# A change to a kernel

A Trainium2 kernel in Tile. Each change is traced through the code before it is run; then its result is given, and at the end why.

## The inputs

From the reference program:

~~~python
D_MODEL = 1024
BATCH = 1
SEQ = 512
DEPTH = 1
DEC_BATCH = 8
DEC_SEQ = 4
PAST_LEN = 2048
PAGE_SIZE = 128
RET_HEADS = 4
RET_DK = 128
RET_DV = 256
RET_CHUNK = 128
MLA_HEADS = 8
MLA_Q_LORA = 384
MLA_KV_LORA = 256
MLA_D_NOPE = 128
MLA_D_ROPE = 64
MLA_D_V = 128
MLA_Q_BLOCK = 128
N_MEM = 256
X_HEADS = 4
X_HD = 64
N_BRANCH = 3
D_FF = -(-8 * D_MODEL // (3 * 256)) * 256
ROPE_BASE = 10000.0
RMS_EPS = 1e-6
IN_SIZES = (RET_HEADS * RET_DK, RET_HEADS * RET_DK, RET_HEADS * RET_DV, RET_HEADS * RET_DV,
            MLA_Q_LORA, MLA_KV_LORA, MLA_D_ROPE, X_HEADS * X_HD, N_BRANCH * D_MODEL)
D_IN = (2 * RET_HEADS * RET_DK + 2 * RET_HEADS * RET_DV + MLA_Q_LORA + MLA_KV_LORA
        + MLA_D_ROPE + X_HEADS * X_HD + N_BRANCH * D_MODEL)
kernel_name = 'hybrid_retention_mla_memory_decoder_step'
~~~

The reference program's inputs, by name, type and shape:

~~~text
x_prompt: float32 [1, 512, 1024]
x_sample: float32 [8, 4, 1024]
mem_prompt: float32 [1, 256, 1024]
cache_ckv: float32 [1, 160, 128, 256]
cache_kpe: float32 [1, 160, 128, 64]
page_table: int32 [8, 16]
state_ret: float32 [1, 8, 4, 128, 256]
cache_mem_k: float32 [1, 8, 256, 4, 64]
cache_mem_v: float32 [1, 8, 256, 4, 64]
norm_mix_pre: float32 [1, 1024]
norm_mix_post: float32 [1, 1024]
norm_ffn_pre: float32 [1, 1024]
norm_ffn_post: float32 [1, 1024]
norm_mem: float32 [1, 1024]
norm_q_lat: float32 [1, 384]
norm_kv_lat: float32 [1, 256]
w_in: float32 [1, 1024, 7104]
w_uq: float32 [1, 384, 1536]
w_uk: float32 [1, 8, 256, 128]
w_uv: float32 [1, 8, 256, 128]
w_mem_k: float32 [1, 1024, 256]
w_mem_v: float32 [1, 1024, 256]
w_ret_o: float32 [1, 1024, 1024]
w_mla_o: float32 [1, 1024, 1024]
w_x_o: float32 [1, 256, 1024]
w_out: float32 [1, 1024, 1024]
w_ffn_gate: float32 [1, 1024, 2816]
w_ffn_up: float32 [1, 1024, 2816]
w_ffn_down: float32 [1, 2816, 1024]
~~~

## The kernel

This version passes the check below. Parts that the changes do not touch are left out, as marked.

~~~python
import numpy as np
from contextlib import ExitStack, nullcontext
import concourse.bass as bass
import concourse.tile as tile
from concourse import mybir
from concourse._compat import with_exitstack
F32 = mybir.dt.float32
F32R = mybir.dt.float32r
BF16 = mybir.dt.bfloat16
I32 = mybir.dt.int32
U32 = mybir.dt.uint32
AF = mybir.ActivationFunctionType
ALU = mybir.AluOpType
AX = mybir.AxisListType
PSUM = bass.MemoryType.PSUM
D = 1024
NP, NS, NT = 512, 32, 544
HALF = 272
HALVES = ((0, HALF), (HALF, NT))
RH, DK, DV = 4, 128, 256
MH, QL, KVL, DR = 8, 384, 256, 64
DB, DS, PAST, PG = 8, 4, 2048, 128
XH, XD, NM = 4, 64, 256
DFF = 2816
NF = DFF // 128
EPS = 1e-6
MSCALE = float((128 + 64) ** -0.5)
XSCALE = float(XD ** -0.5)
NEG = -1e30
G_PRE, G_POST, G_FPRE, G_FPOST, G_MEM, G_Q, G_KV = 0, 8, 16, 24, 32, 40, 43
T_RQ, T_RK, T_RV, T_RG, T_CQ, T_CKV, T_KPE, T_XQ, T_G = 0, 4, 8, 16, 24, 27, 29, 30, 32
def _lg():
    return np.log1p(-np.exp2(np.float32(-5.0) - np.arange(RH, dtype=np.float32))).astype(np.float32)
GAM128 = [float(np.exp(np.float32(128.0) * g)) for g in _lg()]
GAM4 = [float(np.exp(np.float32(4.0) * g)) for g in _lg()]
def host_constants():
    f = np.float32
    pos = np.concatenate([np.arange(NP), np.tile(PAST + np.arange(DS), DB)]).astype(f)
    def rope_tab(half):
        inv = np.power(10000.0, (-np.arange(half, dtype=f) / f(half)).astype(np.float64)).astype(f)
        ang = (pos[None, :] * inv[:, None]).astype(np.float64)
        c, s = np.cos(ang).astype(f), np.sin(ang).astype(f)
        rep = 128 // (2 * half)
        return np.tile(np.concatenate([c, c]), (rep, 1)), np.tile(np.concatenate([s, -s]), (rep, 1))
    cr, sr = rope_tab(64)
# ... lines 46 to 51 left out
    qdec = np.tile(np.stack([np.exp((i + 1) * g) for g in lg])[None], (128, 1, 1)).astype(f)
# ... lines 53 to 56 left out
    kdecs[:] = np.tile(np.stack([np.exp((3 - t) * g) * ks for g in lg], 1), (4, 1))
    same = (bt[:, None] // 4) == (bt[None, :] // 4)
    dt_ = t[None, :] - t[:, None]
    decs = np.zeros((128, RH, 32), f)
    decs[:] = np.tile(np.stack([np.where(same & (dt_ >= 0), np.exp(np.maximum(dt_, 0) * g), 0) * ks for g in lg], 1), (4, 1, 1))
    bmask = np.zeros((128, DB), f)
    bmask[:96] = np.tile((bt[:, None] // 4) == np.arange(8)[None, :], (3, 1))
# ... lines 64 to 72 left out
C_CM, C_DEC, C_QDEC, C_DECS, C_KDEC, C_KDECS, C_BM, C_SM, C_END = np.cumsum(
    [0, 128, 512, 512, 128, 4, 4, 8, 16]).tolist()
def blocks(w):
    k, n = w.shape
    return np.ascontiguousarray(w.reshape(k // 128, 128, n // 128, 128).transpose(2, 1, 0, 3)).reshape(n // 128, 128, k)
def host_layout(x_prompt, x_sample, mem_prompt, cache_ckv, cache_kpe, page_table, state_ret,
# ... lines 79 to 104 left out
    n["w_ukT"] = c(uk.reshape(2, 4, 256, 128).transpose(0, 3, 1, 2)).reshape(2, 128, 1024)
    pair = lambda a: a.reshape(4, 2, 2, 128, 128).transpose(0, 3, 2, 1, 4).reshape(4, 128, 512)
    n["w_ukv"] = c(np.concatenate([pair(uk), pair(w_uv[0])], 2))
    n["w_mk"] = blocks(w_mem_k[0])
    n["w_mv"] = c(w_mem_v[0].reshape(2, 4, 128, 256).transpose(0, 2, 1, 3)).reshape(2, 128, 1024)
# ... lines 110 to 112 left out
    n["w_out"] = blocks(w_out[0])
    n["w_fg"] = blocks(w_ffn_gate[0])
    n["w_fu"] = blocks(w_ffn_up[0])
    n["w_fd"] = blocks(w_ffn_down[0])
    n["tabs"], n["small"], n["ident"], n["pidx"] = host_constants()
    return n
OUTS = {"yT": (D, NT), "ckvT": (KVL, NT), "kpeT": (DR, NT), "ret_p": (RH, DK, DV),
# ... lines 120 to 126 left out
    kp, kv = cs(r["kpeT"])
    return (yp.reshape(1, NP, D), ys.reshape(DB, DS, D),
            cp.reshape(1, 1, NP, KVL), kp.reshape(1, 1, NP, DR),
            cv.reshape(1, DB, DS, KVL), kv.reshape(1, DB, DS, DR),
            r["ret_p"].reshape(1, 1, RH, DK, DV),
            c(r["ret_s"].reshape(RH, DK, DB, DV).transpose(2, 0, 1, 3)).reshape(1, DB, RH, DK, DV),
            c(r["mkT"].T).reshape(1, 1, NM, XH, XD), r["mv"].reshape(1, 1, NM, XH, XD))
@with_exitstack
def step(ctx: ExitStack, tc: tile.TileContext, I, O):
    nc = tc.nc
    V, S, G, PE, SY = nc.vector, nc.scalar, nc.gpsimd, nc.tensor, nc.sync
    live = []
    halfs = (slice(0, 64), slice(64, 128))
    AB = [4]
    SQB = [3]
    NA, FB = 4, 31
    WQ = [SY]
    RB = [5, 5, 4]
    def pool(name, side="left", bufs=1, **kw):
        live.append(tc.alloc_tile_pool(name=name, bufs=bufs, side=side, reuse_waits="tile", **kw))
        return live[-1]
    def free(*ps):
        for p in ps:
            live.remove(p)
            p.release()
    cst = pool("cst")
    ring = pool("ring")
    mm = pool("mm", space=PSUM)
    mmx = pool("mmx", space=PSUM)
    MX = [1, 0]
    def mm_tile(name):
        MX[1] += 1
        if MX[1] % (2 + MX[0]) < MX[0]:
            return mmx.tile([128, 512], F32, tag="mmx", name=name, bufs=MX[0])
        return mm.tile([128, 512], F32, tag="mm", name=name, bufs=2)
    def f32(ap):
        return ap.bitcast(F32)
    def wraw(src, n):
        raw = ring.tile([128, 512], F32, tag="wr", name="wr", bufs=RB[0])[:, :n]
        WQ[0].dma_start(raw, src)
        return raw
    def wload(src, n, lo=V):
        raw = wraw(src, n)
        wh = ring.tile([128, 512], F32R, tag="wh", name="wh", bufs=RB[1])[:, :n]
        wl = ring.tile([128, 512], F32R, tag="wl", name="wl", bufs=RB[2])[:, :n]
        S.copy(wh, raw)
        lo.tensor_tensor(wl, raw, f32(wh), op=ALU.subtract)
        return wh, wl
    def wk(src, lo=V):
        n = src.shape[1]
        return [(*wload(src[:, c:min(c + 512, n)], min(512, n - c), lo), 0, min(512, n - c) // 128) for c in range(0, n, 512)]
    done = []
    def dense(ws, xh, xl, evac, halves=HALVES, ps=None):
        if ps is None:
            ps = [mm_tile("mm") for _ in halves]
        nk = sum(k for _, _, _, k in ws)
        for p, (s, e) in zip(ps, halves):
            i = 0
            for wh, wl, off, kc in ws:
                for k in range(kc):
                    a = wh[:, off + 128 * k:off + 128 * k + 128]
                    b = wl[:, off + 128 * k:off + 128 * k + 128]
                    PE.matmul(p[:, :e - s], lhsT=a, rhs=xh[i][:, s:e], start=i == 0, stop=False)
                    PE.matmul(p[:, :e - s], lhsT=a, rhs=xl[i][:, s:e], start=False, stop=False)
                    done.append(PE.matmul(p[:, :e - s], lhsT=b, rhs=xh[i][:, s:e], start=False, stop=i == nk - 1))
                    i += 1
        for p, (s, e) in zip(ps, halves):
            evac(p[:, :e - s], s, e)
    def split(x, hi, lo):
        S.copy(hi, x)
        V.tensor_tensor(lo, x, f32(hi), op=ALU.subtract)
    def rsqrt(ss, n, width, out, mult=1.0):
        p = ss.shape[0]
        v = cst.tile([128, 8], F32, tag="rs_v", name="rs_v", bufs=4)[:p, :n]
        y = cst.tile([128, 8], F32, tag="rs_y", name="rs_y", bufs=4)[:p, :n]
        t = cst.tile([128, 8], F32, tag="rs_t", name="rs_t", bufs=4)[:p, :n]
        k = cst.tile([128, 8], I32, tag="rs_k", name="rs_k", bufs=4)[:p, :n]
        V.tensor_scalar(v, ss, mult / width, mult * EPS, op0=ALU.mult, op1=ALU.add)
        V.tensor_scalar(k, v.bitcast(I32), 1, None, op0=ALU.logical_shift_right)
        V.tensor_scalar(y.bitcast(I32), k, -1.0, float(0x5F3759DF), op0=ALU.mult, op1=ALU.add)
        for it in range(3):
            V.tensor_tensor(t, y, y, op=ALU.mult)
            V.scalar_tensor_tensor(t, t, -0.5, v, op0=ALU.mult, op1=ALU.mult)
            V.scalar_tensor_tensor(out if it == 2 else y, t, 1.5, y, op0=ALU.add, op1=ALU.mult)
    def together(first, loads):
        for d in loads:
            tc.add_manual_dep(first.ins, d.ins.name,
                              mybir.DependencyInfo(mybir.DependencyClass.Sync, mybir.DependencyReason.DATA), reason="together")
    ident = cst.tile([128, 128], F32, tag="ident", name="ident")
    gains = cst.tile([128, 45], F32, tag="gains", name="gains")
    ones = cst.tile([128, 1], F32, tag="ones", name="ones")
    SY.dma_start(gains, I["gains"])
    V.memset(ones, 1.0)
    def gain(c):
        return gains[:, c:c + 1]
    def col_stats(at, sq, halves, width, out=None, r=None, r0=None, tag="at", bufs=None):
        bl = []
        for i, (s, e) in enumerate(halves):
            o = s
            while o < e:
                c = min(128, e - o)
                st = min(o, halves[-1][1] - 128)
                bl.append((st, o - st, o - s, c, i))
                o += c
        ps = at.tile([128, 512], F32, tag=tag, name="st", bufs=bufs or AB[0])
        for j, b in enumerate(bl):
            for i, q in enumerate(sq):
                PE.matmul(ps[:, j:j + 1], lhsT=q[:, b[0]:b[0] + 128], rhs=ones, start=i == 0, stop=i == len(sq) - 1)
        nb = len(bl)
        if r is None:
            r = cst.tile([128, 8], F32, tag="rs_r", name="rs_r", bufs=4)
        if r0 is None:
            rsqrt(ps[:, :nb], nb, width, r[:, :nb])
        else:
            f = cst.tile([128, 8], F32, tag="rs_f", name="rs_f", bufs=2)
            V.tensor_tensor(f[:, :nb], ps[:, :nb], r0[:, :nb], op=ALU.mult)
            V.tensor_tensor(f[:, :nb], f[:, :nb], r0[:, :nb], op=ALU.mult)
            rsqrt(f[:, :nb], nb, width, r[:, :nb])
            V.tensor_tensor(r[:, :nb], r[:, :nb], r0[:, :nb], op=ALU.mult)
        pbs = []
        for i, (s, e) in enumerate(halves):
            pb = at.tile([128, 512], F32, tag=tag, name="sb", bufs=bufs or AB[0])
            for j, (_, r0, o, c, h) in enumerate(bl):
                if h == i:
                    PE.matmul(pb[:, o:o + c], lhsT=r[:, j:j + 1].to_broadcast([128, 128]),
                              rhs=ident[:, r0:r0 + c], start=True, stop=True)
            pbs.append(pb[:, :e - s])
            if out is not None:
                (S.copy if i else V.tensor_copy)(out[:, s:e], pb[:, :e - s])
        return r, pbs
    big = pool("big")
    latp = pool("latp")
    small = latp.tile([128, C_END], F32, tag="small", name="small")
    def slot(name, dt=F32):
        return big.tile([128, NT], dt, tag="big", name=name, bufs=41)
    xp = pool("xp", "right")
    at = pool("at0", "right", space=PSUM)
    AB[0] = 2
    def at_tile(name):
        return at.tile([128, 512], F32, tag="at", name=name, bufs=AB[0])
    def sq_tile(name):
        return at.tile([128, 512], F32, tag="sq", name=name, bufs=SQB[0])
    first = {}
    cqw = []
    uh, ul = [], []
    xs = slot("xs")
    for k in range(8):
        x = xp.tile([128, NT], F32, tag="x", name="x", bufs=8)
        SY.dma_start(x, I["xT"][128 * k:128 * k + 128, :])
        h = slot("uh", F32R)
        l = slot("ul", F32R)
        V.tensor_scalar(h, x, gain(G_PRE + k), None, op0=ALU.mult)
        V.scalar_tensor_tensor(l, x, gain(G_PRE + k), f32(h), op0=ALU.mult, op1=ALU.subtract)
        if k == 0:
            S.square(xs, x)
        else:
            sq = xp.tile([128, NT], F32, tag="sq", name="sq", bufs=7)
            S.square(sq, x)
            G.tensor_tensor(xs, xs, sq, op=ALU.add)
        uh.append(h)
        ul.append(l)
        if k < 2:
            cqw.append(wload(I["w_in"][T_CQ][:, 512 * k:512 * k + 512], 512))
            first[T_CQ] = [(*w, 0, 4) for w in cqw]
        if k == 3:
            first[T_CQ + 1] = wk(I["w_in"][T_CQ + 1], G)
    SY.dma_start(ident, I["ident"])
    first[T_CQ + 2] = wk(I["w_in"][T_CQ + 2], G)
    tabs = latp.tile([128, 2, NT], F32, tag="tabs", name="tabs")
    cosP, sinP = tabs[:, 0, :], tabs[:, 1, :]
    rtab = [slot("rtab") for _ in range(2)]
    R1 = slot("R1")
    r1 = cst.tile([128, 8], F32, tag="r1", name="r1")
    def slot512(name, dt=F32):
        return slot(name, dt)[:, :512]
    free(xp)
    keep = pool("keep", "right")
    mk = keep.tile([128, 2, NM], F32, tag="mk", name="mk")
    mv = keep.tile([128, 2, NM], F32, tag="mv", name="mv")
    qla = keep.tile([128, 2, DB, MH, DS], F32, tag="qla", name="qla")
    qpz = [keep.tile([128, DB, MH // 2, 2, DS], F32, tag="qpz", name="qpz", bufs=2) for _ in range(2)]
    retp = pool("retp", "right")
    def w_in(t, evac, ps=None):
        dense(first.pop(t) if t in first else wk(I["w_in"][t]), uh, ul, evac, ps=ps)
    def tmp_tile(name, tag):
        return retp.tile([128, HALF], F32, tag=tag, name=name, bufs=2)
    def rope_evac(cos, sin, quarter, dst):
        def evac(p, s, e):
            n = e - s
            a = tmp_tile("rp_a", "rp_a")
            b = tmp_tile("rp_b", "rp_b")
            for o in range(0, 128, 2 * quarter):
                lo, hi = slice(o, o + quarter), slice(o + quarter, o + 2 * quarter)
                V.tensor_tensor(b[lo, :n], p[hi, :], sin[hi, s:e], op=ALU.mult)
                V.tensor_tensor(b[hi, :n], p[lo, :], sin[lo, s:e], op=ALU.mult)
            V.tensor_tensor(a[:, :n], p, cos[:, s:e], op=ALU.mult)
            G.tensor_tensor(dst[:, s:e], a[:, :n], b[:, :n], op=ALU.add)
        return evac
    def scale_evac(dst):
        def evac(p, s, e):
            V.tensor_tensor(dst[:, s:e], p, R1[:, s:e], op=ALU.mult)
        return evac
    cqh = [latp.tile([128, NP], F32R, tag="cqh", name="cqh", bufs=3) for _ in range(3)]
    cql = [latp.tile([128, NP], F32R, tag="cql", name="cql", bufs=3) for _ in range(3)]
    cqS = latp.tile([128, 3, NS], F32, tag="cqS", name="cqS")
    ckh = [latp.tile([128, NP], F32R, tag="ckh", name="ckh", bufs=2) for _ in range(2)]
    ckl = [latp.tile([128, NP], F32R, tag="ckl", name="ckl", bufs=2) for _ in range(2)]
    ckS = latp.tile([128, 2, NS], F32, tag="ckS", name="ckS")
    kpS = latp.tile([128, NS], F32, tag="kpS", name="kpS")
    kph = latp.tile([128, NP], F32R, tag="kph", name="kph")
    kpz = [latp.tile([128, NP], F32R, tag="kpz", name="kpz", bufs=2) for _ in range(2)]
    def latent_project(t0, n):
        raw, ss = [], slot("lss")
        for i in range(n):
            r_ = slot("lraw")
            sq = ss if i == 0 else slot("lsq")
            def evac(p, s, e):
                S.copy(r_[:, s:e], p)
                S.square(sq[:, s:e], p)
            w_in(t0 + i, evac, [sq_tile("mm"), sq_tile("mm")] if t0 + i == T_CQ + 1 else None)
# ... lines 347 to 350 left out
    def latent_stats(ss, width):
        rb = slot("lrb")
        col_stats(at, [ss], HALVES, width, rb, None, r1)
        return rb
    def latent_norm(raw, rb, g0, done):
        for i, x in enumerate(raw):
            V.scalar_tensor_tensor(x, x, gain(g0 + i), rb, op0=ALU.mult, op1=ALU.mult)
            done(i, x)
    def cq_done(i, x):
        split(x[:, :NP], cqh[i], cql[i])
        G.tensor_copy(cqS[:, i, :], x[:, NP:])
    def ckv_done(i, x):
        SY.dma_start(O["ckvT"][128 * i:128 * i + 128, :], x)
        split(x[:, :NP], ckh[i], ckl[i])
        G.tensor_copy(ckS[:, i, :], x[:, NP:])
# ... lines 366 to 375 left out
        G.tensor_tensor(rtab[j], rtab[j], R1, op=ALU.mult)
# ... lines 377 to 392 left out
    def sample_q(c2, j):
        w = [slot("wuq")[:, :384] for _ in range(2)]
        for i in range(2):
            SY.dma_start(w[i], I["w_uq"][2 * c2 + i][:, 384 * j:384 * j + 384])
        pq = sq_tile("pq")
        for k in range(3):
            for i in range(2):
                r = 32 * (2 * c2 + i)
                PE.matmul(pq[r:r + 32, :128], lhsT=cqS[:, k, :], rhs=w[i][:, 128 * k:128 * k + 128],
                          start=k == 0, stop=k == 2, tile_position=(0, r))
        rows = slice(64 * c2, 64 * c2 + 64)
        S.copy(qts[rows, 128 * j:128 * j + 128], pq[rows, :128])
    def sample_t():
        pq = sq_tile("pqT")
        for j in range(3):
            PE.transpose(pq[:, 128 * j:128 * j + 128], qts[:, 128 * j:128 * j + 128], ident)
        S.copy(qn.rearrange("p (c j) t -> p j c t", j=2), pq[:, :256].rearrange("p (j c t) -> p j c t", j=2, c=4))
        S.copy(qp.rearrange("p c t -> p (c t)"), pq[:, 256:384])
    def sample_pe():
        ra = retp.tile([128, 4, NS], F32, tag="ra", name="ra")
        rb = retp.tile([128, 4, NS], F32, tag="rb", name="rb")
# ... lines 414 to 418 left out
        G.tensor_tensor(qp, ra, rb, op=ALU.add)
# ... lines 420 to 442 left out
    at = pool("at1", "right", space=PSUM)
    AB[0], SQB[0] = 4, 1
    oh, ol = [], []
    sgS = retp.tile([128, RH, 2, NS], F32, tag="sgS", name="sgS")
    orS = retp.tile([128, DV], F32, tag="orS", name="orS")
    qm = retp.tile([128, RH, 288], F32, tag="qm", name="qm")
    G.memset(qm, 0.0)
    sm = retp.tile([128, NS], F32, tag="sm", name="sm")
    vtS = retp.tile([128, DV], F32, tag="vtS", name="vtS")
    kst, vst = [], []
    NEW = slice(96, 128)
# ... lines 454 to 473 left out
    def memory_kv(mrb, mr):
        for n in range(2):
            def evac(p, s, e):
                V.tensor_tensor(mk[:, n], p, mrb, op=ALU.mult)
            dense(wk(I["w_mk"][n]), mnh, mnl, evac, ((0, NM),))
# ... lines 479 to 493 left out
    def silu_evac(dst):
        def evac(p, s, e):
            z = tmp_tile("z", "rp_a")
            t = tmp_tile("zt", "rp_b")
            n = e - s
            V.tensor_tensor(z[:, :n], p, R1[:, s:e], op=ALU.mult)
            S.activation(t[:, :n], z[:, :n], AF.Tanh, scale=0.5)
            V.scalar_tensor_tensor(dst[:, s:e], t[:, :n], 1.0, z[:, :n], op0=ALU.add, op1=ALU.mult)
        return evac
    def gate_evac(dst):
        def evac(p, s, e):
            z = tmp_tile("gz", "rp_a")[:, :e - s]
            V.tensor_tensor(z, p, R1[:, s:e], op=ALU.mult)
            S.activation(dst[:, s:e], z, AF.Tanh, scale=0.5)
        return evac
    gA = []
    SH = (1, 2)
    def step_(h):
        if h in SH and steps:
            steps.pop(0)()
# ... lines 514 to 537 left out
        for b2 in range(DB // 2):
# ... lines 539 to 565 left out
    for h in range(RH):
        oh += [slot("oh", F32R) for _ in range(2)]
        ol += [slot("ol", F32R) for _ in range(2)]
        qT = retp.tile([128, NT], F32, tag="qT", name="qT", bufs=2)
        kT = retp.tile([128, NT], F32, tag="kT", name="kT", bufs=2)
# ... lines 571 to 573 left out
        vT = [retp.tile([128, NT], F32, tag="vT", name="vT", bufs=2) for _ in range(2)]
# ... lines 575 to 596 left out
        kd = retp.tile([128, 4, 128], F32, tag="kd", name="kd")
        S.mul(kd, pk, small[:, C_KDEC + h:C_KDEC + h + 1])
        vt = retp.tile([128, 4, DV], F32, tag="vt", name="vt")
# ... lines 600 to 606 left out
        kst.append(retp.tile([96, 128], F32R, tag="kst", name="kst", bufs=4))
        vst.append(retp.tile([96, DV], F32R, tag="vst", name="vst", bufs=4))
# ... lines 609 to 612 left out
        for c2 in range(2):
            pu = at_tile("pu").rearrange("p (c e) -> p c e", c=2)
            for c in range(2):
                cc = 2 * c2 + c
                PE.matmul(pu[:, c, :], lhsT=kd[:, cc, :], rhs=vt[:, cc, :], start=True, stop=True)
                s_ = retp.tile([128, DV], F32, tag="state", name="state", bufs=4)
# ... lines 619 to 624 left out
        ssq = retp.tile([128, 4], F32, tag="ssq", name="ssq", bufs=2)
        rr = retp.tile([128, 4], F32, tag="rr", name="rr", bufs=2)
        on = retp.tile([128, 4, DV], F32, tag="on", name="on", bufs=1)
# ... lines 628 to 640 left out
        sg = [retp.tile([128, NT], F32, tag="sg", name="sg", bufs=2) for _ in range(2)]
# ... lines 642 to 659 left out
    ssqS = retp.tile([128, 1], F32, tag="ssqS", name="ssqS")
    rrS = retp.tile([128, 1], F32, tag="rrS", name="rrS")
    onS = retp.tile([128, DV], F32, tag="onS", name="onS")
    S.activation(onS, orS, AF.Square, accum_out=ssqS)
    rsqrt(ssqS, 1, DV, rrS, 4.0)
    V.tensor_scalar(onS, orS, rrS, None, op0=ALU.mult)
# ... lines 666 to 668 left out
    ogS = retp.tile([128, 2, RH, NS], F32, tag="ogS", name="ogS")
# ... lines 670 to 674 left out
    at = pool("at1", "right", space=PSUM)
    sa = pool("sa", "right", space=PSUM)
    AB[0] = 2
    def sa_tile(name):
        return sa.tile([128, 512], F32, tag="sa", name=name, bufs=3)
    gp = pool("gp", "right")
    def gate_evac(dst):
        def evac(p, s, e):
            z = gp.tile([128, HALF], F32, tag="gz", name="gz", bufs=2)[:, :e - s]
            V.tensor_tensor(z, p, R1[:, s:e], op=ALU.mult)
            S.activation(dst[:, s:e], z, AF.Tanh, scale=0.5)
        return evac
    acc, gB = [], []
    gts_a = list(gA)
    def gate_a():
        t = gp.tile([128, NT], F32, tag="gt", name="gt", bufs=2)
        w_in(T_G + len(gts_a), gate_evac(t))
        gts_a.append(t)
    def branch_a(n):
        t = gts_a[n]
        a = slot("acc")
        def evac(p, s, e):
            V.scalar_tensor_tensor(a[:, s:e], t[:, s:e], 1.0, p, op0=ALU.add, op1=ALU.mult)
        dense(wk(I["w_ret_o"][n]), oh, ol, evac)
        acc.append(a)
# ... lines 700 to 705 left out
    pidx = smp.tile([128, 2], I32, tag="pidx", name="pidx")
    SY.dma_start(pidx, I["pidx"])
    ptk = smp.tile([128, DB * 16], I32, tag="ptk", name="ptk")
    SY.dma_start(ptk, I["ptab"].rearrange("b g -> (b g)").unsqueeze(0).to_broadcast([128, DB * 16]))
    ixk = smp.tile([128, DB * 16], U32, tag="ixk", name="ixk")
    ixv = smp.tile([128, DB * 8], U32, tag="ixv", name="ixv")
    V.tensor_scalar(ixk, ptk, 128.0, None, op0=ALU.mult)
# ... lines 713 to 719 left out
    olT = smp.tile([128, 2, MH, DB, DS], F32, tag="olT", name="olT")
    omS = latp.tile([128, MH, NS], F32, tag="omS", name="omS")
    paged = []
    def gate_b(n):
        t = slot("gB")
        w_in(T_G + 8 + n, gate_evac(t))
        gB.append(t)
# ... lines 727 to 730 left out
        units.append(lambda n=n: branch_a(n))
    gts = [None] * 8
    def gate_c(n):
        t = gts[n] = slot("gc") if n in (0, 1, 7) else xtp.tile([128, NT], F32, tag="gc", name="gc", bufs=5)
        w_in(T_G + 16 + n, gate_evac(t))
# ... lines 736 to 740 left out
    def deal(lead, size):
        need = ahead + int(share * blocks_[0])
        blocks_[0] += size
        while len(done) < need:
            units.pop(0)()
        if need > ahead:
            tc.add_manual_dep(lead.ins, done[need - 1].ins.name,
                              mybir.DependencyInfo(mybir.DependencyClass.NoSync, mybir.DependencyReason.SCHED_ONLY), reason="dealt")
    for g in range(2):
# ... lines 750 to 752 left out
        cn = smS.tile([16, KVL], F32, tag="cn", name="cn")
        S.copy(cn, pn[:16, :KVL])
        sc = smS.tile([128, PAST + 16], F32, tag="sc", name="sc", bufs=1)
        mx = smS.tile([128, 5], F32, tag="mx", name="mx", bufs=2)
        for c2 in range(4):
            ps = sa_tile("ps_sc")
            for c in range(2):
                kt, loads = [], []
                for b in range(4):
                    k_ = smS.tile([128, 2, 320], F32, tag="kt", name="kt", bufs=12)
# ... lines 763 to 799 left out
        nm = smS.tile([128, 3], F32, tag="nm", name="nm", bufs=2)
        V.reduce_max(nm[:, 0:1], mx, axis=AX.X)
        V.tensor_scalar(nm[:, 0:1], nm[:, 0:1], -MSCALE, None, op0=ALU.mult)
        S.activation(sc, sc, AF.Exp, bias=nm[:, 0:1], scale=MSCALE, accum_out=nm[:, 1:2])
# ... lines 804 to 807 left out
        pnS = smS.tile([16, 128], F32, tag="pnS", name="pnS")
        S.copy(pnS, pn[:16, :128])
        po = sa.tile([128, 512], F32, tag="sa", name="po", bufs=3)
        PE.matmul(po[:, :KVL], lhsT=pnS, rhs=cn, start=True, stop=False)
        for c in range(8):
            vt, loads = [], []
            pT = smS.tile([128, 264], F32, tag="pT", name="pT", bufs=3)
            pg = pT[0:1, 256:258].bitcast(I32)
            for b in range(4):
                v_ = smS.tile([128, 2, KVL], F32, tag="kt", name="vt_", bufs=12)
# ... lines 818 to 839 left out
        ols = smS.tile([128, KVL], F32, tag="ols", name="ols", bufs=1)
# ... lines 841 to 856 left out
    oms = smS.tile([128, 256], F32, tag="pT", name="oms", bufs=3)
# ... lines 858 to 864 left out
    at = pool("at2", "right", space=PSUM)
    gp = pool("gp2", "right")
    xtp = pool("xtp", "right")
    def ax_tile(tag, bufs=1):
        return at.tile([128, 512], F32, tag=tag, name=tag, bufs=bufs)
    XB = {"smk": ("kv", 4), "smv": ("kv", 4), "xp": ("xp", 3), "pTx": ("pTx", 4)}
    def xt(name):
        tag, bufs = XB.get(name, ("xm", 2))
        return xtp.tile([128, 512], F32, tag=tag, name=name, bufs=bufs)
# ... lines 874 to 878 left out
    def softmax2(p3, dst, scale):
        st = cst.tile([128, 8], F32, tag="sm2", name="sm2", bufs=4)
        V.reduce_max(st[:, 0:2], p3, axis=AX.X)
        V.tensor_scalar(st[:, 2:4], st[:, 0:2], -scale, None, op0=ALU.mult)
        for u in range(2):
            S.activation(dst[:, u], p3[:, u], AF.Exp, bias=st[:, 2 + u:3 + u], scale=scale, accum_out=st[:, 4 + u:5 + u])
        V.reciprocal(st[:, 6:8], st[:, 4:6])
        for u in range(2):
            V.tensor_scalar(dst[:, u], dst[:, u], st[:, 6 + u:7 + u], None, op0=ALU.mult)
# ... lines 888 to 939 left out
    for hp in range(2):
        pts = []
        for hh in range(2):
            rows, other = halfs[hh], halfs[1 - hh]
            kl = xtp.tile([128, NM], F32R, tag="xkl", name="xkl", bufs=2)
            kh = xtp.tile([128, NM], F32R, tag="xkh", name="xkh", bufs=2)
            qs = xtp.tile([128, NP], F32R, tag="xqs", name="xqs", bufs=2)
# ... lines 947 to 953 left out
            for q2 in range(2):
                p = ax_tile("xs", 2).rearrange("p (u m) -> p u m", u=2)
                for u in range(2):
                    q0 = 128 * (2 * q2 + u)
                    PE.matmul(p[:, u], lhsT=qs[:, q0:q0 + 128], rhs=kh, start=True, stop=False)
                    PE.matmul(p[:, u], lhsT=qs[:, q0:q0 + 128], rhs=kl, start=False, stop=True)
                pr = xt("xp").rearrange("p (u m) -> p u m", u=2)
                softmax2(p, pr, XSCALE)
# ... lines 962 to 977 left out
    for n in range(8):
        t = gts[n]
        if n % 2 == 0:
            wh, wl = wload(I["w_x_o"][n // 4][:, 512 * (n // 2 % 2):512 * (n // 2 % 2) + 512], 512)
        def evac(p, s, e):
            z = gp.tile([128, HALF], F32, tag="gz", name="gm", bufs=2)[:, :e - s]
            V.scalar_tensor_tensor(z, t[:, s:e], 1.0, p, op0=ALU.add, op1=ALU.mult)
            G.tensor_tensor(acc[n][:, s:e], acc[n][:, s:e], z, op=ALU.add)
        dense([(wh, wl, 256 * (n % 2), 2)], oxh, oxl, evac)
    free(xtp, gp, keep, at, mmx)
    MX[0] = 0
    at = pool("at4", "right", space=PSUM)
    prm = pool("prm", "right")
    omh = [slot("omh", F32R) for _ in range(MH)]
# ... lines 992 to 995 left out
    idr = prm.tile([128, 128], BF16, tag="idr", name="idr")
    cmr = prm.tile([128, 128], BF16, tag="cmr", name="cmr")
    V.tensor_copy(idr, ident)
    V.tensor_copy(cmr, small[:, C_CM:C_CM + 128])
    def p512(name, tag, bufs, dt=F32R, rows=128):
        return prm.tile([rows, 512], dt, tag=tag, name=name, bufs=bufs)
    def prepare(c):
        qh, ql, qs, kh, kl = [], [], [], [], []
        lo = G if c else V
        for hh in range(2):
            a, b = p512("qh", "qh", 3), p512("ql", "ql", 3)
            dense(wk(I["w_uq"][c][:, 384 * hh:384 * hh + 384], lo), cqh, cql, lambda p, s, e: split(p, a, b), full)
            qh.append(a)
            ql.append(b)
        def evac(p, s, e):
            a, b = slot512("ra"), slot512("rb")
            x, eng = (slot512("rx"), G) if c else (p, V)
            if c:
                S.copy(x, p)
            for o in (0, 64):
                l_, h_ = slice(o, o + 32), slice(o + 32, o + 64)
                for d, r in ((l_, h_), (h_, l_)):
                    eng.tensor_tensor(b[d], x[r], sinP[r, :NP], op=ALU.mult)
            V.tensor_tensor(a, p, cosP[:, :NP], op=ALU.mult)
            G.tensor_tensor(a, a, b, op=ALU.add)
            for hh in range(2):
                rows, other = halfs[hh], halfs[1 - hh]
                q_ = slot512("qs", F32R)
                S.copy(q_[rows], a[rows])
                V.tensor_tensor(q_[other], a[rows], f32(q_[rows]), op=ALU.subtract)
                qs.append(q_)
        dense(wk(I["w_uq"][c][:, 768:], lo), cqh, cql, evac, full)
        wh, wl = wload(I["w_ukv"][c][:, :512], 512, lo)
        for hh in range(2):
            a, b = p512("kh", "kh", 3), p512("kl", "kl", 3)
            p = mm_tile("pk")
            i = 0
            for l in range(2):
                o = 256 * l + 128 * hh
                for w, x in ((wh, ckh), (wh, ckl), (wl, ckh)):
                    PE.matmul(p, lhsT=w[:, o:o + 128], rhs=x[l], start=i == 0, stop=i == 5)
                    i += 1
            split(p, a, b)
            kh.append(a)
            kl.append(b)
        wh, wl = wload(I["w_ukv"][c][:, 512:], 512, lo)
        vh, vl = [[p512(v, v, 3).rearrange("p (k d) -> p k d", k=4) for _ in range(2)] for v in ("vh", "vl")]
        for k2 in range(2):
            p = mm_tile("pv")
            for k in range(2):
                kb = 2 * k2 + k
                i = 0
                for l in range(2):
                    o = 256 * l
                    for x, w in ((ckh, wh), (ckl, wh), (ckh, wl)):
                        PE.matmul(p[:, 256 * k:256 * k + 256], lhsT=x[l][:, 128 * kb:128 * kb + 128], rhs=w[:, o:o + 256],
                                  start=i == 0, stop=i == 5)
# ... lines 1053 to 1057 left out
    def attend(c, qh, ql, qs, kh, kl, vh, vl):
        for hh in range(2):
            po = at.tile([128, 512], F32, tag="ato", name="pvo", bufs=1)
            for q2 in range(2):
                pth, ptl = pts[q2]
                for u in range(2):
                    qb = 2 * q2 + u
                    n = 128 * (qb + 1)
                    q_ = slice(128 * qb, n)
                    p = at.tile([128, 512], F32, tag="ats", name="ps_s", bufs=3)
                    PE.matmul(p[:, :n], lhsT=qh[hh][:, q_], rhs=kh[hh][:, :n], start=True, stop=False)
                    PE.matmul(p[:, :n], lhsT=qh[hh][:, q_], rhs=kl[hh][:, :n], start=False, stop=False)
                    PE.matmul(p[:, :n], lhsT=ql[hh][:, q_], rhs=kh[hh][:, :n], start=False, stop=False)
                    PE.matmul(p[:, :n], lhsT=qs[hh][:, q_], rhs=kph[:, :n], start=False, stop=False)
                    PE.matmul(p[:, :n], lhsT=qs[hh][:, q_], rhs=kpz[hh][:, :n], start=False, stop=False)
                    PE.matmul(p[:, q_], lhsT=idr, rhs=cmr, start=False, stop=True)
                    st = cst.tile([128, 8], F32, tag="sm2", name="sm2", bufs=4)
                    V.reduce_max(st[:, 0:1], p[:, :n], axis=AX.X)
                    V.tensor_scalar(st[:, 1:2], st[:, 0:1], -MSCALE, None, op0=ALU.mult)
                    pr = p512("pr", "pr", 3, F32)
                    S.activation(pr[:, :n], p[:, :n], AF.Exp, bias=st[:, 1:2], scale=MSCALE, accum_out=st[:, 2:3])
                    V.reciprocal(st[:, 3:4], st[:, 2:3])
                    V.tensor_scalar(pr[:, :n], pr[:, :n], st[:, 3:4], None, op0=ALU.mult)
                    pt = at.tile([128, 4, 128], F32, tag="att", name="ptm", bufs=2)
                    for kb in range(qb + 1):
                        PE.transpose(pt[:, kb, :], pr[:, 128 * kb:128 * kb + 128], ident)
                    w_ = slice(128 * u, 128 * u + 128)
                    split(pt[:, :qb + 1], pth[:, :qb + 1, w_], ptl[:, :qb + 1, w_])
                for kb in range(2 * q2 + 2):
                    c0 = 128 if kb == 2 * q2 + 1 else 0
                    o = po[:, 256 * q2 + c0:256 * q2 + 256]
                    for a, b in ((vh, pth), (vh, ptl), (vl, pth)):
                        PE.matmul(o, lhsT=a[hh][:, kb, :], rhs=b[:, kb, c0:], start=kb == 0 and a is vh and b is pth,
                                  stop=kb == 2 * q2 + 1 and a is vl)
            split(po, omh[2 * c + hh][:, :NP], oml[2 * c + hh][:, :NP])
    pts = [[prm.tile([128, 2 * q2 + 2, 256], F32R, tag=f"pt{q2}", name="pt", bufs=2) for _ in range(2)] for q2 in range(2)]
# ... lines 1094 to 1099 left out
    NE, HE = 4, 6
    for n in range(NE):
        def evac(p, s, e):
            z = slot("mz")[:, :e - s]
            V.scalar_tensor_tensor(z, gB[n][:, s:e], 1.0, p, op0=ALU.add, op1=ALU.mult)
            G.tensor_tensor(acc[n][:, s:e], acc[n][:, s:e], z, op=ALU.add)
        dense(wk(I["w_mla_o"][n][:, :128 * HE], G), omh, oml, evac)
    free(prm, at, latp)
    mmx = pool("mmx", space=PSUM)
    AB[0], MX[0] = 2, 3
    at = pool("at5", "right", space=PSUM)
    ffn = pool("ffn")
    A, B = ((HALVES[0],), (HALVES[1],))
    def fslot(name, dt=F32):
        return ffn.tile([128, NT], dt, tag="ffn", name=name, bufs=FB)
    def htile(name, bufs=3):
        return ffn.tile([128, HALF], F32, tag=name, name=name, bufs=bufs)
    def wslots(src, alloc, lo=V):
        ws = []
        for c in range(0, src.shape[1], 512):
            n = min(512, src.shape[1] - c)
            raw = wraw(src[:, c:c + n], n)
            wh, wl = alloc("wsh", F32R)[:, :n], alloc("wsl", F32R)[:, :n]
            S.copy(wh, raw)
            lo.tensor_tensor(wl, raw, f32(wh), op=ALU.subtract)
            ws.append((wh, wl, 0, n // 128))
        return ws
    mh, ml, wo = [None] * 8, [None] * 8, []
    for i, n in enumerate((4, 0, 5, 1, 6, 2, 7, 3)):
        a, b = mh[n], ml[n] = slot("mh", F32R), slot("ml", F32R)
        def evac(p, s, e):
            m = htile("m_a")
            V.scalar_tensor_tensor(m, gB[n][:, s:e], 1.0, p, op0=ALU.add, op1=ALU.mult)
            V.tensor_tensor(m, m, acc[n][:, s:e], op=ALU.add)
            S.mul(a[:, s:e], m, 0.5)
            V.scalar_tensor_tensor(b[:, s:e], m, 0.5, f32(a[:, s:e]), op0=ALU.mult, op1=ALU.subtract)
        h0 = HE if n < NE else 0
        dense(wk(I["w_mla_o"][n][:, 128 * h0:]), omh[h0:], oml[h0:], evac)
        wo.append(wslots(I["w_out"][i], fslot if i < 7 else slot, G if i % 2 else V))
    def normed_evac(dst, ss, n, g0, last=None):
        def evac(p, s, e):
            if n == 0:
                S.square(ss[:, s:e], p)
            elif last is not None:
                S.square(last[:, s:e], p)
            else:
                q = htile("m_q")
                S.square(q, p)
                V.tensor_tensor(ss[:, s:e], ss[:, s:e], q, op=ALU.add)
            S.mul(dst[n][:, s:e], p, gain(g0 + n))
        return evac
    hres = [slot("h") for _ in range(8)]
    fh, fl = [fslot("fh", F32R) for _ in range(8)], [fslot("fl", F32R) for _ in range(8)]
    ss1, ss2, R2 = slot("ss1"), slot("ss2"), slot("R2")
    def residual(half):
        (s, e), = half
        _, (rb,) = col_stats(at, [ss1], half, D)
        for n in range(8):
            x = htile("xr", 4)
            SY.dma_start(x, I["xT"][128 * n:128 * n + 128, s:e])
            t = hres[n][:, s:e]
            V.tensor_tensor(t, t, rb, op=ALU.mult)
            (G if n % 2 else V).tensor_tensor(t, t, x, op=ALU.add)
            S.mul(fh[n][:, s:e], t, gain(G_FPRE + n))
            V.scalar_tensor_tensor(fl[n][:, s:e], t, gain(G_FPRE + n), f32(fh[n][:, s:e]), op0=ALU.mult, op1=ALU.subtract)
            if n == 0:
                S.square(ss2[:, s:e], t)
            else:
                q = htile("r_q", 2)
                S.square(q, t)
                G.tensor_tensor(ss2[:, s:e], ss2[:, s:e], q, op=ALU.add)
        col_stats(at, [ss2], half, D, R2, tag="at2", bufs=1)
    dh, dl = [], []
    gz = {}
    def gate_up(j, ws, half, up):
        def gevac(p, s, e):
            z = htile("m_z", 2)
            V.tensor_tensor(z, p, R2[:, s:e], op=ALU.mult)
            t = htile("m_a")
            S.activation(t, z, AF.Tanh, scale=0.5)
            g_ = htile("m_g", 4)
            V.scalar_tensor_tensor(g_, t, 1.0, z, op0=ALU.add, op1=ALU.mult)
            G.tensor_tensor(g_, g_, R2[:, s:e], op=ALU.mult)
            gz[j, s] = g_
        def uevac(p, s, e):
            t = htile("m_q")
            V.tensor_tensor(t, gz[j, s], p, op=ALU.mult)
            S.mul(dh[j][:, s:e], t, 0.5)
            V.scalar_tensor_tensor(dl[j][:, s:e], t, 0.5, f32(dh[j][:, s:e]), op0=ALU.mult, op1=ALU.subtract)
        dense(ws, fh, fl, uevac if up else gevac, half)
    def d_slots(alloc):
        dh.append(alloc("dh", F32R))
        dl.append(alloc("dl", F32R))
    for n in range(8):
        dense(wo[n], mh, ml, normed_evac(hres, ss1, n, G_POST), A)
    first_ = [(0, up, wslots(I["w_fu" if up else "w_fg"][0], slot)) for up in range(2)]
    residual(A)
    for n in range(8):
        dense(wo[n], mh, ml, normed_evac(hres, ss1, n, G_POST), B)
    residual(B)
    for j in range(1, NA):
        for up in range(2):
            src = I["w_fu" if up else "w_fg"][j]
            first_.append((j, up, wslots(src, slot) if j < NA - 1 else wk(src)))
    for j in range(NA):
        d_slots(fslot)
    for half in (A, B):
        for j, up, ws in first_:
            gate_up(j, ws, half, up)
    for j in range(NA, NF):
        d_slots(slot if j < NA + 15 else fslot)
        gate_up(j, wk(I["w_fg"][j]), HALVES, 0)
        gate_up(j, wk(I["w_fu"][j]), HALVES, 1)
    yb = [fslot("yb") for _ in range(8)]
    ss3, ss4, rb3 = fslot("ss3"), fslot("ss4"), fslot("rb3")
    yT = O["yT"].rearrange("(k p) t -> p k t", p=128)
    def output(half):
        (s, e), = half
        _, (rb,) = col_stats(at, [ss3, ss4] if half is B else [ss3], half, D)
        for k in range(4):
            if k == 1:
                S.copy(rb3[:, s:e], rb)
            o = fslot("yo").rearrange("p (u t) -> p u t", u=2)
            for u in range(2):
                n = 2 * k + u
                t = yb[n][:, s:e]
                eng = G if n in (5, 7) else V
                eng.tensor_tensor(t, t, rb3[:, s:e] if eng is G else rb, op=ALU.mult)
                eng.tensor_tensor(o[:, u], t, hres[n][:, s:e], op=ALU.add)
            SY.dma_start(yT[:, 2 * k:2 * k + 2, s:e], o)
    for n in range(6):
        dense(wk(I["w_fd"][n]), dh, dl, normed_evac(yb, ss3, n, G_FPOST))
    for half in (A, B):
        for n in range(6, 8):
            dense(wk(I["w_fd"][n]), dh, dl, normed_evac(yb, ss3, n, G_FPOST, ss4 if n == 7 and half is B else None), half)
        output(half)
    free(*live[::-1])
def kernel(**inputs):
    import concourse.bacc as bacc
    from concourse.bass_utils import run_bass_kernel_spmd
    arrays = host_layout(**{k: np.asarray(v) for k, v in inputs.items()})
    nc = bacc.Bacc("TRN2", target_bir_lowering=False, num_devices=1, dynamic_dma_scratch_size=8192)
    ins = {k: nc.dram_tensor(k, a.shape, mybir.dt.from_np(a.dtype), kind="ExternalInput").ap() for k, a in arrays.items()}
    outs = {k: nc.dram_tensor(k, s, F32, kind="ExternalOutput").ap() for k, s in OUTS.items()}
    with tile.TileContext(nc, schedule_with_timeline_sim=True) as tc:
        step(tc, ins, outs)
    r = run_bass_kernel_spmd(nc, [arrays], core_ids=[0])
    return host_outputs(r.results[0])
~~~

## The check

Each version is built for the chip and then run in the instruction-level simulator with its race detector on. The run must end, and the outputs must be finite and agree with the reference within bounds. A version can fail by a data race, a semaphore race, a deadlock, NaN or inf, wrong values, a read of memory that it has not written, or a refusal by the build. The simulator fills memory that was never written with NaN and refuses most reads of bytes that still belong to an earlier tile. Tile gives a tile its slot at its first write; tiles of one tag take their slots in the order in which the code first writes them, while other ready work may be reordered; a deadlock over slots is found when the kernel is built. The race detector takes semaphore waits and drains, with what follows from them, as order. Queue order serves between TensorE's matmuls and transposes, except in the row-tile case below; on another engine it does not order a compute instruction's write after an earlier compute instruction's read, whatever the distance. It also counts as data races, when nothing orders them, two engines on one PSUM bank and 32-partition quadrant, reads included; two matmuls from different row tiles of one tiling mode into one bank and quadrant; and two Pool instructions in which different Q7 cores both read or both write the same 16 partitions, the cores being counted from each operand's start partition. A wait on an engine's compute instruction covers its earlier compute instructions. Most reads of SBUF or PSUM bytes last written under another tensor's name are refused, padding included.

## Change 1, to the kernel above

~~~diff
--- before.py
+++ after.py
@@ -139,7 +139,7 @@
     halfs = (slice(0, 64), slice(64, 128))
     AB = [4]
     SQB = [3]
-    NA, FB = 4, 31
+    NA, FB = 4, 34
     WQ = [SY]
     RB = [5, 5, 4]
     def pool(name, side="left", bufs=1, **kw):
@@ -1149,47 +1149,126 @@
             S.mul(dst[n][:, s:e], p, gain(g0 + n))
         return evac
     hres = [slot("h") for _ in range(8)]
-    fh, fl = [fslot("fh", F32R) for _ in range(8)], [fslot("fl", F32R) for _ in range(8)]
-    ss1, ss2, R2 = slot("ss1"), slot("ss2"), slot("R2")
+    fn = [fslot("fn") for _ in range(8)]
+    ss1, ss2 = slot("ss1"), slot("ss2")
+    forms = {}
+    def form(name, i, x):
+        t = fslot(name, F32R)
+        hi, lo = t[:, :HALF], t[:, HALF:]
+        S.copy(hi, x)
+        V.tensor_tensor(lo, x, f32(hi), op=ALU.subtract)
+        forms[name, i] = hi, lo
     def residual(half):
         (s, e), = half
         _, (rb,) = col_stats(at, [ss1], half, D)
         for n in range(8):
-            x = htile("xr", 4)
+            x = htile("xr", 8)
             SY.dma_start(x, I["xT"][128 * n:128 * n + 128, s:e])
             t = hres[n][:, s:e]
             V.tensor_tensor(t, t, rb, op=ALU.mult)
             (G if n % 2 else V).tensor_tensor(t, t, x, op=ALU.add)
-            S.mul(fh[n][:, s:e], t, gain(G_FPRE + n))
-            V.scalar_tensor_tensor(fl[n][:, s:e], t, gain(G_FPRE + n), f32(fh[n][:, s:e]), op0=ALU.mult, op1=ALU.subtract)
             if n == 0:
                 S.square(ss2[:, s:e], t)
             else:
-                q = htile("r_q", 2)
+                q = htile("m_q")
                 S.square(q, t)
                 G.tensor_tensor(ss2[:, s:e], ss2[:, s:e], q, op=ALU.add)
-        col_stats(at, [ss2], half, D, R2, tag="at2", bufs=1)
+        _, (rb,) = col_stats(at, [ss2], half, D, tag="at2", bufs=1)
+        for n in range(8):
+            V.scalar_tensor_tensor(fn[n][:, s:e], hres[n][:, s:e], gain(G_FPRE + n), rb, op0=ALU.mult, op1=ALU.mult)
+            form(f"f{1 + n // 4}{1 if half is A else 2}", n % 4, fn[n][:, s:e])
+    def sums():
+        (a0, a1), = A
+        (b0, b1), = B
+        for i in range(4):
+            f11, f12 = fn[i][:, a0:a1], fn[i][:, b0:b1]
+            f21, f22 = fn[i + 4][:, a0:a1], fn[i + 4][:, b0:b1]
+            t1, t2, t3, t4 = [htile("xr", 8) for _ in range(4)]
+            G.tensor_tensor(t3, f22, f12, op=ALU.subtract)
+            form("t3", i, t3)
+            G.tensor_tensor(t1, f12, f11, op=ALU.subtract)
+            V.tensor_tensor(t2, f22, t1, op=ALU.subtract)
+            form("t2", i, t2)
+            V.tensor_tensor(t4, f21, t2, op=ALU.subtract)
+            form("t4", i, t4)
+            form("t1", i, t1)
     dh, dl = [], []
     gz = {}
+    def gate_out(key, z):
+        t = htile("m_a")
+        S.activation(t, z, AF.Tanh, scale=0.5)
+        g_ = gz[key] = htile("m_g", 6)
+        V.scalar_tensor_tensor(g_, t, 1.0, z, op0=ALU.add, op1=ALU.mult)
+    def up_out(key, u):
+        j, s = key
+        t = htile("m_q")
+        V.tensor_tensor(t, gz[key], u, op=ALU.mult)
+        o = slice(s, s + HALF)
+        S.mul(dh[j][:, o], t, 0.5)
+        V.scalar_tensor_tensor(dl[j][:, o], t, 0.5, f32(dh[j][:, o]), op0=ALU.mult, op1=ALU.subtract)
+    def product(p, w, x, first, last=True, skip=False):
+        wh, wl = w
+        for i in range(4):
+            a, b = wh[:, 128 * i:128 * i + 128], wl[:, 128 * i:128 * i + 128]
+            xh, xl = forms[x, i]
+            PE.matmul(p, lhsT=a, rhs=xh, start=first and i == 0, stop=False, skip_group_check=skip)
+            PE.matmul(p, lhsT=a, rhs=xl, start=False, stop=False, skip_group_check=skip)
+            PE.matmul(p, lhsT=b, rhs=xh, start=False, stop=last and i == 3, skip_group_check=skip)
     def gate_up(j, ws, half, up):
-        def gevac(p, s, e):
-            z = htile("m_z", 2)
-            V.tensor_tensor(z, p, R2[:, s:e], op=ALU.mult)
-            t = htile("m_a")
-            S.activation(t, z, AF.Tanh, scale=0.5)
-            g_ = htile("m_g", 4)
-            V.scalar_tensor_tensor(g_, t, 1.0, z, op0=ALU.add, op1=ALU.mult)
-            G.tensor_tensor(g_, g_, R2[:, s:e], op=ALU.mult)
-            gz[j, s] = g_
-        def uevac(p, s, e):
-            t = htile("m_q")
-            V.tensor_tensor(t, gz[j, s], p, op=ALU.mult)
-            S.mul(dh[j][:, s:e], t, 0.5)
-            V.scalar_tensor_tensor(dl[j][:, s:e], t, 0.5, f32(dh[j][:, s:e]), op0=ALU.mult, op1=ALU.subtract)
-        dense(ws, fh, fl, uevac if up else gevac, half)
-    def d_slots(alloc):
-        dh.append(alloc("dh", F32R))
-        dl.append(alloc("dl", F32R))
+        (s, _), = half
+        h = 1 if half is A else 2
+        p = mm_tile("mm")[:, :HALF]
+        for c, w in enumerate(ws):
+            product(p, w[:2], f"f{1 + c}{h}", c == 0, c == 1)
+        (up_out if up else gate_out)((j, s), p)
+    def pair(src, j, up):
+        out = up_out if up else gate_out
+        a11, a21, a22 = wraw(src[j][:, :512], 512), wraw(src[j + 1][:, :512], 512), wraw(src[j + 1][:, 512:], 512)
+        a12 = wraw(src[j][:, 512:], 512)
+        def hl(x):
+            wh = ring.tile([128, 512], F32R, tag="wh", name="wh", bufs=RB[1])
+            wl = ring.tile([128, 512], F32R, tag="wl", name="wl", bufs=RB[2])
+            S.copy(wh, x)
+            V.tensor_tensor(wl, x, f32(wh), op=ALU.subtract)
+            return wh, wl
+        def comb(x, y, op):
+            t = slot512("ws")
+            G.tensor_tensor(t, x, y, op=op)
+            return t
+        def keep_(p, name):
+            t = ffn.tile([128, HALF], F32, tag="xr", name=name, bufs=8)
+            S.copy(t, p)
+            return t
+        b1, b2, b3 = [mm_tile(n)[:, :HALF] for n in ("b1", "b2", "b3")]
+        product(b1, hl(a11), "f11", True, skip=True)
+        p1 = keep_(b1, "p1")
+        s3 = comb(a11, a21, ALU.subtract)
+        product(b2, hl(s3), "t3", True, skip=True)
+        p7 = keep_(b2, "p7")
+        s1 = comb(a21, a22, ALU.add)
+        s2 = comb(s1, a11, ALU.subtract)
+        product(b1, hl(s2), "t2", False, skip=True)
+        u2 = keep_(b1, "u2")
+        product(b2, hl(a22), "t4", False, skip=True)
+        z = htile("m_z", 3)
+        V.tensor_tensor(z, b2, u2, op=ALU.add)
+        out((j + 1, 0), z)
+        product(b1, hl(s1), "t1", False, skip=True)
+        u4 = keep_(b1, "u4")
+        z = htile("m_y", 2)
+        G.tensor_tensor(z, u4, p7, op=ALU.add)
+        out((j + 1, HALF), z)
+        product(b3, hl(a12), "f21", True)
+        z = htile("m_z", 3)
+        V.tensor_tensor(z, b3, p1, op=ALU.add)
+        out((j, 0), z)
+        s4 = comb(a12, s2, ALU.subtract)
+        product(b1, hl(s4), "f22", False, skip=True)
+        out((j, HALF), b1)
+    def d_slots(alloc, n=1):
+        for _ in range(n):
+            dh.append(alloc("dh", F32R))
+            dl.append(alloc("dl", F32R))
     for n in range(8):
         dense(wo[n], mh, ml, normed_evac(hres, ss1, n, G_POST), A)
     first_ = [(0, up, wslots(I["w_fu" if up else "w_fg"][0], slot)) for up in range(2)]
@@ -1202,15 +1281,39 @@
             src = I["w_fu" if up else "w_fg"][j]
             first_.append((j, up, wslots(src, slot) if j < NA - 1 else wk(src)))
     for j in range(NA):
-        d_slots(fslot)
-    for half in (A, B):
-        for j, up, ws in first_:
-            gate_up(j, ws, half, up)
-    for j in range(NA, NF):
-        d_slots(slot if j < NA + 15 else fslot)
-        gate_up(j, wk(I["w_fg"][j]), HALVES, 0)
-        gate_up(j, wk(I["w_fu"][j]), HALVES, 1)
-    yb = [fslot("yb") for _ in range(8)]
+        d_slots(slot)
+    for j, up, ws in first_:
+        gate_up(j, ws, A, up)
+    sums()
+    for j, up, ws in first_:
+        gate_up(j, ws, B, up)
+    NB = 12
+    def pairs(j0, j1):
+        for j in range(j0, j1, 2):
+            d_slots(slot if j > j0 else fslot, 2)
+            pair(I["w_fg"], j, 0)
+            pair(I["w_fu"], j, 1)
+    pairs(NA, NB)
+    yb = [slot("yb") for _ in range(8)]
+    for n in range(8):
+        def evac(p, s, e):
+            S.copy(yb[n][:, s:e], p)
+        dense(wk(I["w_fd"][n][:, :128 * NB]), dh, dl, evac)
+    pairs(NB, NF)
+    def y_evac(n, last=None):
+        def evac(p, s, e):
+            t = yb[n][:, s:e]
+            V.tensor_tensor(t, t, p, op=ALU.add)
+            if n == 0:
+                S.square(ss3[:, s:e], t)
+            elif last is not None:
+                S.square(last[:, s:e], t)
+            else:
+                q = htile("m_q")
+                S.square(q, t)
+                V.tensor_tensor(ss3[:, s:e], ss3[:, s:e], q, op=ALU.add)
+            S.mul(t, t, gain(G_FPOST + n))
+        return evac
     ss3, ss4, rb3 = fslot("ss3"), fslot("ss4"), fslot("rb3")
     yT = O["yT"].rearrange("(k p) t -> p k t", p=128)
     def output(half):
@@ -1228,10 +1331,10 @@
                 eng.tensor_tensor(o[:, u], t, hres[n][:, s:e], op=ALU.add)
             SY.dma_start(yT[:, 2 * k:2 * k + 2, s:e], o)
     for n in range(6):
-        dense(wk(I["w_fd"][n]), dh, dl, normed_evac(yb, ss3, n, G_FPOST))
+        dense(wk(I["w_fd"][n][:, 128 * NB:]), dh[NB:], dl[NB:], y_evac(n))
     for half in (A, B):
         for n in range(6, 8):
-            dense(wk(I["w_fd"][n]), dh, dl, normed_evac(yb, ss3, n, G_FPOST, ss4 if n == 7 and half is B else None), half)
+            dense(wk(I["w_fd"][n][:, 128 * NB:]), dh[NB:], dl[NB:], y_evac(n, ss4 if n == 7 and half is B else None), half)
         output(half)
     free(*live[::-1])
 def kernel(**inputs):
~~~

### Trace

1. The hunks, in order.
 - `FB` goes from 31 to 34, the slots of tag "ffn".
 - `fh`, `fl`, `R2` go. `fn` (8 fslots) and `forms` (F32R fslots holding hi and lo side by side) come.
 - `residual`: "xr" 4 to 8, "r_q" replaced by "m_q", the second `col_stats` returns its PSUM tile, and `fn` and forms are written from it.
 - `sums` builds t1 to t4.
 - `gate_out`, `up_out`, `product`, `gate_up` and `pair` replace the gate and up path. Tags: "m_g" 6, "m_z" 3, "m_y" 2, "xr", and "big" under the name "ws".
 - The loops become `pairs(4, 12)`, a first `w_fd` part into `yb` (now in "big"), `pairs(12, 22)` and a second `w_fd` part through `y_evac`.

2. Space, per partition.
 - Ring: (5+5+4)*2048 = 28672. Big: 41*2176 = 89216. "ffn": 34*2176 = 73984.
 - Half tiles: xr 8, m_q 3, m_a 3, m_g 6, m_z 3, m_y 2 = 25*1088 = 27200. Sum: 219072.
 - cst, padded to 32 bytes: ident 512, gains 192, ones 32, rs_v/y/t/k 512, rs_r 128, rs_f 64, r1 32, sm2 128 = 1600. Total: 220672.
 - Trn2 has 229376 active bytes. With `dynamic_dma_scratch_size=8192` taken off, about 221,000 remain, so a few hundred are spare. It fits, narrowly, on the printed tiles.
 - PSUM: mm 2, mmx 3, at 2, at2 1 = 8 banks.

3. Does `residual(A)` stall for "ffn" slots?
 - `wo` holds 7*4 = 28 of 34. `residual(A)` wants fn 8 + f11 4 + f21 4 = 16, in the order fn0, f11_0, fn1, and so on.
 - Six slots are free; the other ten come when the B pass releases wo[0], wo[1], wo[2].
 - The B pass needs mm banks, `hres[:, 272:544]`, `ss1` and "m_q". The seven m_q tiles of `residual(A)` all come before its first `fn`, so they drain without one.
 - The at2 bank stays held by `rb` meanwhile, but the B pass takes no at2 tile. No cycle forms.

4. `sums`: is there room for 16 more forms?
 - Live: fn 8 + f forms 16 = 24, leaving 10 free. Trip i=0 takes 4 (6 left) and then frees fn[0] and fn[4] (8).
 - i=1: 4, then 6. i=2: 2, then 4. i=3: 0, then 2. Every trip fits.
 - The xr tiles t3, t1, t2, t4 take 4 of 8 and are released after their forms.

5. Where do dh[4], dl[4], dh[5], dl[5] go, with 32 forms of 34?
 - `d_slots(slot if j > j0 else fslot, 2)` asks for 4 fslots at j=4, against 2 free.
 - f12 is read only by `gate_up` with half B, and `pair` never names it. Its 4 tiles are released after the last B `gate_up`, so 6 are free for 4.
 - At j=12 another 4 are asked with 2 free. dh[4..5] are released by the eighth `dense` of the first `w_fd` part, which comes earlier and waits for nothing of j=12.

6. "big", 41 slots.
 - Early: mh, ml 16 + wo[7] 4 + hres 8 + ss1, ss2 + first_[0] 8 = 38.
 - After the B pass: hres 8 + first_ for j 0 to 2, 24 + dh, dl for j 0 to 3, 8 = 40, with ss1 and ss2 dead after `residual(B)`.
 - Through pairs(4, 12): hres 8 + 8 + 12 (j 6 to 11) = 28, then yb 36; ws adds 4 in one call of `pair`, giving 40.
 - pairs(12, 22): the 20 dh/dl slots of the first part are gone; hres 8 + yb 8 + 16 = 32 plus ws. It closes.

7. Ring and banks in `pair`.
 - Four raw tiles of 5; a12 is held to `s4`, and no other raw tile of the same call waits on it.
 - Seven wh/wl pairs are used in sequence, each released by its own product.
 - b1, b2, b3 take three of the five mm/mmx banks and are written in creation order.
 - m_g: four values live until the up call and two spare; later gates wait for up calls already issued ahead.
 - xr: p1, p7, u2, u4, four of 8.

8. Does the continued accumulation hold? `product(b1, hl(a11), "f11", True, ...)` starts with `start=True` at i=0. `keep_` copies it, then `product(b1, hl(s2), "t2", False, ...)` has start False.
 - The Trainium skill's PSUM page states that a matmul without first_mm adds where the bit is set, that ScalarE leaves bits alone, that a last flag has no effect, and that a synchronised read in mid-group is allowed.
 - b2 and b3 are other banks, so their starts clear nothing of b1. The copy between is a read-then-write pair that Tile tracks.
 - `skip_group_check` is passed on every b1 and b2 product; b3 is one complete group.

9. Algebra.
 - t1 = f12−f11, t2 = f22−t1, t3 = f22−f12, t4 = f21−t2. s1 = a21+a22, s2 = s1−a11, s3 = a11−a21, s4 = a12−s2.
 - u2 = P1+P6. C21 = u2+P7+a22·t4 is `b2 + u2` to (j+1, 0).
 - C22 = u4+P7, with p7 copied before b2 grows, goes to (j+1, 272). C11 = b3+p1 goes to (j, 0).
 - C12 = P1+P6+P5+s4·f22 is b1 at the end, to (j, 272).
 - Test of C22: its a11 terms are f11 + f12 − f22 − t2, and t2 = f22−f12+f11, leaving f11+f12−f22−f22+f12−f11 plus f22−f12 from P7 and f11−f12 from P5. Is that zero? The line has P1 = f11, P6 = −t2 = −f22+f12−f11, P7 = f22−f12.

10. Correcting the sum in step 9: P5 = s1·t1 holds no a11, so the a11 terms are f11 + (−f22+f12−f11) + (f22−f12) = 0. The a21 terms: t2 − t3 + t1 = f12. The a22 terms: t2 + t1 = f22. C22 is right.

11. Scale and shapes.
 - Formerly z = p·R2 and g·R2; now `rb` multiplies `fn` once, so both gate and up are normalised, and the 0.5 stays in `up_out`.
 - `w_fd` splits 1536 into 12 blocks over dh[0:12] and 1280 into 10 over `dh[NB:]`; pairs run j = 4..10 and 12..20.
 - `y_evac` adds the second part before squaring and applies the gain after. ss3 is bound before its first call. Half B alone writes ss4 for n=7, and `col_stats` reads it from 272 to 544.

12. Operand legality.
 - Pool touches only SBUF, raw weights, fn, xr and ws among it; in `pair`, PSUM values reach it through `keep_`.
 - Each Vector instruction has at most one PSUM input (b2, b3, b1, p or rb), all starting at partition 0.
 - `gate_out` reads b1 on ScalarE and then VectorE, but the second needs `t`, so the two do not meet on the bank.
 - `S.square(q, t)` then `S.mul(t, t, ...)` is a read followed by a write of tracked tile bytes, which Tile orders.

13. Unwritten bytes? hi and lo each fill 272 of 544. `fn` is written A then B before `sums`. dh and dl get columns 0:272 and 272:544 under their own names before any `dense`. ws uses 512 columns, all written.

14. Rounding: the combinations are formed in fp32 and then split hi/lo with three products, so added error stays a small multiple of the earlier scheme's; the check's bounds leave some doubt.

15. Forecast: no fault was followed to a failure. The riskiest access is the accumulation onto b1 after `keep_` has read it, closed by `first=False` on a bank whose bits the first product set. Slots (step 5) and the few hundred spare bytes come next. A pass is expected.

Verdict before the run: it passes the check (chance of passing: 77 in 100).

### Result

The version passed the check.

## Why change 1 passed

A near version deadlocked:

~~~text
DeadlockException: Deadlock detected!
Tile dl_12015 (needed by I-12317, InstTensorScalarPtr from kernel.py::1208) is waiting for a slot of tag 'ffn' of pool 'ffn' (bufs=31); all of that tag's slots are held by dh_12014, dh_12016, dl_12017, f11_10993, f11_10997, f11_11001, f11_11005, f21_11009, f21_11013, f21_11017, f21_11021, f22_11375, f22_11379, f22_11383, f22_11387, t1_11719, t1_11739, t1_11759, t1_11779, t2_11712, t2_11732, t2_11752, t2_11772, t3_11707, t3_11727, t3_11747, t3_11767, t4_11716, t4_11736, t4_11756, t4_11776.
[cut]
~~~

From that version to this one (the hunks that bear on the fault; 3 others are left out):

~~~diff
--- before.py
+++ after.py
@@ -140,5 +140,5 @@
     AB = [4]
     SQB = [3]
-    NA, FB = 4, 31
+    NA, FB = 4, 34
     WQ = [SY]
     RB = [5, 5, 4]
@@ -1163,5 +1163,5 @@
         _, (rb,) = col_stats(at, [ss1], half, D)
         for n in range(8):
-            x = htile("xr", 4)
+            x = htile("xr", 8)
             SY.dma_start(x, I["xT"][128 * n:128 * n + 128, s:e])
             t = hres[n][:, s:e]
@@ -1171,5 +1171,5 @@
                 S.square(ss2[:, s:e], t)
             else:
-                q = htile("r_q", 2)
+                q = htile("m_q")
                 S.square(q, t)
                 G.tensor_tensor(ss2[:, s:e], ss2[:, s:e], q, op=ALU.add)
@@ -1184,5 +1184,5 @@
             f11, f12 = fn[i][:, a0:a1], fn[i][:, b0:b1]
             f21, f22 = fn[i + 4][:, a0:a1], fn[i + 4][:, b0:b1]
-            t1, t2, t3, t4 = [htile("xr", 4) for _ in range(4)]
+            t1, t2, t3, t4 = [htile("xr", 8) for _ in range(4)]
             G.tensor_tensor(t3, f22, f12, op=ALU.subtract)
             form("t3", i, t3)
@@ -1237,22 +1237,22 @@
             return t
         def keep_(p, name):
-            t = htile(name, 2)
+            t = ffn.tile([128, HALF], F32, tag="xr", name=name, bufs=8)
             S.copy(t, p)
             return t
         b1, b2, b3 = [mm_tile(n)[:, :HALF] for n in ("b1", "b2", "b3")]
-        product(b1, hl(a11), "f11", True)
+        product(b1, hl(a11), "f11", True, skip=True)
         p1 = keep_(b1, "p1")
         s3 = comb(a11, a21, ALU.subtract)
-        product(b2, hl(s3), "t3", True)
+        product(b2, hl(s3), "t3", True, skip=True)
         p7 = keep_(b2, "p7")
         s1 = comb(a21, a22, ALU.add)
         s2 = comb(s1, a11, ALU.subtract)
-        product(b1, hl(s2), "t2", False)
+        product(b1, hl(s2), "t2", False, skip=True)
         u2 = keep_(b1, "u2")
-        product(b2, hl(a22), "t4", False)
+        product(b2, hl(a22), "t4", False, skip=True)
         z = htile("m_z", 3)
         V.tensor_tensor(z, b2, u2, op=ALU.add)
         out((j + 1, 0), z)
-        product(b1, hl(s1), "t1", False)
+        product(b1, hl(s1), "t1", False, skip=True)
         u4 = keep_(b1, "u4")
         z = htile("m_y", 2)
@@ -1291,5 +1291,5 @@
     def pairs(j0, j1):
         for j in range(j0, j1, 2):
-            d_slots(slot if len(dh) % 4 else fslot, 2)
+            d_slots(slot if j > j0 else fslot, 2)
             pair(I["w_fg"], j, 0)
             pair(I["w_fu"], j, 1)
~~~

The tightest place is the tag "ffn". The near version's message lists its 31 slots: 12 forms f11, f21, f22, 16 forms t1 to t4, and dh_12014, dh_12016, dl_12017. The lines `d_slots(slot if len(dh) % 4 else fslot, 2)` ask for four there at j=4, so 32 tiles meet `FB` = 31. dl_12015 waits for a slot that only later pairs or the first `w_fd` part would release, and those in turn need this pair. The rule, slots held by tiles still to be read, comes from the message.

Here `FB` is 34, so 28 + 4 = 32 leaves two free. The f12 forms are already gone, since `pair` never reads them; the message's list lacks them too.

`slot if j > j0` matters as well: `len(dh) % 4` is 0 again at j=8, which would ask for four more, 36 against 34 (not run). Now j=6, 8 and 10 use "big". At j=12 the first `w_fd` part has released the four of j=4.

The three added slots cost 3*2176 = 6528 bytes. Dropping "r_q" (2) and the tags p1, p7, u2, u4 (2 each), less four more "xr", returns 6*1088 = 6528.

On a chip. No chip run of this version is shown, and a pass in the simulator leaves that open.

The trace in hindsight. Step 5 decided it: 32 forms of 34 slots, f12 released before the pairs, four asked at j=4, and four more at j=12 only after `w_fd`. The message's holder list agrees. Step 4's count (32 forms after `sums`) supports it.

Step 9 is false at "f11−f12 from P5" and "f11 + f12 − f22 − t2": P5 = s1·t1 holds no a11, and the a11 terms are f11 − t2 + t3 = 0. Step 10 corrects this. The other counts recompute, among them 220672 bytes with a few hundred spare.

The result settles, for the simulator, step 14's doubt on rounding and step 8's on accumulating onto b1 after it was copied. The fit rests on the printed tiles alone, and the build's acceptance agrees.

To carry over. When a change keeps many operand tiles live across a long loop in a tag that also receives the loop's outputs, count the held tiles plus each trip's new ones against `bufs`, for every trip that the selecting condition sends to that tag.
